# A change to a kernel

A Trainium2 kernel in Tile. Each change is traced through the code before it is run; then its result is given, and at the end why.

## The inputs

From the reference program:

~~~python
D_MODEL = 2048
BATCH = 1
SEQ = 1024
DEPTH = 1
GRID_W = 64
CTX_LEN = 256
N_MIXERS = 2
N_HEADS = 16
HEAD_DIM = D_MODEL // N_HEADS
NA_MAX_ROWS = 8
NA_COLS = 16
CONV_WIDTH = 3
N_EXPERTS = 16
EC_FACTOR = 2
D_FF_EXPERT = D_MODEL // 2
N_MOD = 6
RMS_EPS = 1e-6
NEG_INF = -1e30
N_CONV_LAYERS = (DEPTH + N_MIXERS - 1) // N_MIXERS
N_NA_LAYERS = DEPTH // N_MIXERS
kernel_name = "hybrid_shortconv_natten_ecmoe_dit"
_drawn_inputs = setup_inputs
def setup_inputs(seed: int = 0) -> dict:
    key = jax.random.key(seed)
    ks = jax.random.split(key, 20)
    D, F, E = D_MODEL, D_FF_EXPERT, N_EXPERTS
    nrm = jax.random.normal
    return {
        'x': nrm(ks[0], (BATCH, SEQ, D), jnp.float32),
        'c': nrm(ks[1], (BATCH, D), jnp.float32),
        'ctx': nrm(ks[2], (BATCH, CTX_LEN, D), jnp.float32),
        'c_ctx': nrm(ks[3], (D,), jnp.float32),
        'w_ada': nrm(ks[4], (DEPTH, D, N_MOD * D), jnp.float32) * (0.5 * D ** -0.5),
        'b_ada': nrm(ks[5], (DEPTH, N_MOD * D), jnp.float32) * 0.01,
        'norm_g': 1.0 + 0.02 * nrm(ks[6], (DEPTH, 2, D), jnp.float32),
        'conv_w_in': nrm(ks[7], (N_CONV_LAYERS, D, 3 * D), jnp.float32) * D ** -0.5,
        'conv_w': nrm(ks[8], (N_CONV_LAYERS, CONV_WIDTH, D), jnp.float32) * CONV_WIDTH ** -0.5,
        'conv_w_out': nrm(ks[9], (N_CONV_LAYERS, D, D), jnp.float32) * D ** -0.5,
        'attn_w_qkv': nrm(ks[10], (N_NA_LAYERS, D, 3 * D), jnp.float32) * D ** -0.5,
        'attn_w_out': nrm(ks[11], (N_NA_LAYERS, D, D), jnp.float32) * D ** -0.5,
        'attn_rpb': 0.1 * nrm(ks[12], (N_NA_LAYERS, N_HEADS, 2 * NA_MAX_ROWS - 1, 2 * NA_COLS - 1), jnp.float32),
        'w_router': nrm(ks[13], (DEPTH, D, E), jnp.float32) * D ** -0.5,
        'w1': nrm(ks[14], (DEPTH, E, D, F), jnp.float32) * D ** -0.5,
        'w3': nrm(ks[15], (DEPTH, E, D, F), jnp.float32) * D ** -0.5,
        'w2': nrm(ks[16], (DEPTH, E, F, D), jnp.float32) * F ** -0.5,
        'final_g': 1.0 + 0.02 * nrm(ks[17], (D,), jnp.float32),
    }
def setup_inputs(seed=0):
    import zlib
    import numpy as np
    out = dict(_drawn_inputs(seed))
    spreads = {}
    factors = {'b_ada': 3.645, 'norm_g': 3.933, 'final_g': 2.823}
    for name, (base, spread) in spreads.items():
        noise = np.random.default_rng([zlib.crc32(name.encode()), seed]).standard_normal(out[name].shape)
        drawn = base * np.exp(spread * noise) if base else spread * noise
        out[name] = __import__('jax').numpy.asarray(drawn.astype(out[name].dtype))
    for name, factor in factors.items():
        out[name] = (out[name] * factor).astype(out[name].dtype)
    return out
~~~

## The kernel

This version passes the check below. Parts that the changes do not touch are left out, as marked.

~~~python
from contextlib import ExitStack
import concourse.bass as bass
import concourse.tile as tile
from concourse import mybir
from concourse._compat import with_exitstack
F32 = mybir.dt.float32
F32R = mybir.dt.float32r
BF16 = mybir.dt.bfloat16
I32 = mybir.dt.int32
AF = mybir.ActivationFunctionType
OP = mybir.AluOpType
AX = mybir.AxisListType
P = 128
N = 1024
D = 2048
E = 16
F = 1024
CAP = 128
NC_ = N // P
KD = D // P
KF = F // P
EPS = 1e-6
NSLOT = 41
def dram(t, offset, *dims):
    return bass.AP(tensor=t.tensor, offset=t.offset + offset, ap=[list(d) for d in dims])
@with_exitstack
def hybrid_layer(ctx: ExitStack, tc: tile.TileContext, x, c, w_ada, b_ada, norm_g, w_in, w_conv, w_out,
                 w_router, w1, w3, w2, final_g, out):
    nc = tc.nc
    x = x.rearrange("b n d -> (b n) d")
    out = out.rearrange("b n d -> (b n) d")
    consts = ctx.enter_context(tc.tile_pool(name="consts", bufs=1))
    slots = ctx.enter_context(tc.tile_pool(name="slots", bufs=NSLOT))
    scratch = ctx.enter_context(tc.tile_pool(name="scratch", bufs=1, space=bass.MemoryType.DRAM))
    psum = ctx.enter_context(tc.tile_pool(name="psum", bufs=2, space=bass.MemoryType.PSUM))
    ctx.enter_context(tc.manual_schedule())
    def slot(dtype=F32, name="s"):
        return slots.tile([P, 1024], dtype, name=name, tag="s")
    def acc_bank():
        return psum.tile([P, 512], F32, name="acc", tag="acc", bufs=6)
    def tr_bank():
        return psum.tile([P, 512], F32, name="tr", tag="tr", bufs=2)
    mm = nc.tensor.matmul
    def v3(t, b=128):
        return t.rearrange("p (a b) -> p a b", b=b)
    def split(raw, hi=None, lo=None):
        hi = slot(F32R, "hi") if hi is None else hi
        lo = slot(F32R, "lo") if lo is None else lo
        nc.scalar.copy(hi, raw)
        nc.vector.tensor_sub(lo, raw, hi.bitcast(F32))
        return hi, lo
    def rsqrt(y, v, t):
        nc.vector.tensor_scalar(t.bitcast(I32), v.bitcast(I32), 1, None, op0=OP.logical_shift_right)
        nc.vector.tensor_scalar(y.bitcast(I32), t.bitcast(I32), -1.0, float(0x5F3759DF), op0=OP.mult, op1=OP.add)
        nc.vector.tensor_scalar(v, v, -0.5, None, op0=OP.mult)
        for _ in range(3):
            nc.vector.tensor_mul(t, y, y)
            nc.vector.tensor_mul(t, t, v)
            nc.vector.scalar_tensor_tensor(y, t, 1.5, y, op0=OP.add, op1=OP.mult)
    ident = consts.tile([P, P], F32, name="ident")
    iot = consts.tile([P, P], F32, name="iot")
    nc.gpsimd.iota(iot, pattern=[[1, P]], base=0, channel_multiplier=-1, allow_small_or_imprecise_dtypes=True)
    nc.vector.tensor_scalar(ident, iot, 0.0, None, op0=OP.is_equal)
    before = consts.tile([P, P], BF16, name="before")
    nc.vector.tensor_scalar(before, iot, 0.0, None, op0=OP.is_gt)
    ones_b = consts.tile([P, P], BF16, name="ones_b")
    nc.vector.memset(ones_b, 1.0)
    ones = consts.tile([P, 1], F32, name="ones")
    nc.vector.memset(ones, 1.0)
    slot_ids = iot
    nc.gpsimd.iota(slot_ids, pattern=[[1, P]], base=0, channel_multiplier=0, allow_small_or_imprecise_dtypes=True)
    work = ctx.enter_context(ExitStack())
    wp = work.enter_context(tc.tile_pool(name="work", bufs=2))
    rows = slot(name="rows")[:, :P]
    nc.scalar.dma_start(rows[0:16], dram(c, 0, [P, 16], [1, P]))
    nc.scalar.dma_start(rows[16:48], dram(norm_g, 0, [P, 32], [1, P]))
    nc.scalar.dma_start(rows[48:96], dram(w_conv, 0, [P, 48], [1, P]))
    nc.scalar.dma_start(rows[96:128], dram(b_ada, 0, [P, 32], [1, P]))
    wr = consts.tile([P, KD, E], F32, name="wr")
    nc.scalar.dma_start(wr, dram(w_router, 0, [E, P], [P * E, KD], [1, E]))
    ps = tr_bank()
    nc.tensor.transpose(ps[:, :P], rows, ident)
    cols = consts.tile([P, P], F32, name="cols")
    nc.vector.tensor_copy(cols, ps[:, :P])
    silu_c = consts.tile([P, KD], F32, name="silu_c")
# ... lines 86 to 90 left out
    def wc(i, j):
        return cols[:, 48 + 16 * i + j:49 + 16 * i + j]
    rows2 = slot(name="rows2")[:16, :P]
    nc.scalar.dma_start(rows2, dram(final_g, 0, [P, 16], [1, P]))
    ps = tr_bank()
    nc.tensor.transpose(ps[:, :16], rows2, ident[:16, :16])
    fgc = consts.tile([P, KD], F32, name="fgc")
    nc.vector.tensor_copy(fgc, ps[:, :16])
    g2c = consts.tile([P, KD], F32, name="g2c")
    def spread(dst, col, b):
        ps = tr_bank()
        for i in range(4):
            nc.tensor.transpose(ps[:, i * P:(i + 1) * P], col[:, 4 * b + i:4 * b + i + 1].to_broadcast([P, P]), ident)
        nc.scalar.copy(dst, ps)
    G1 = consts.tile([P, KD], F32, name="G1")
    S1 = consts.tile([P, KD], F32, name="S1")
    G2 = consts.tile([P, KD], F32, name="G2")
    S2 = consts.tile([P, KD], F32, name="S2")
    def w4(name):
        return wp.tile([P, 1024], F32, name=name, tag="w4", bufs=6)
    ada1_acc, ada1_raw, ada1_n = {}, {}, [0]
    def load_ada1(upto):
        while ada1_n[0] < min(upto, 32):
            i = ada1_n[0]
            g, q = divmod(i, 4)
            ada1_raw[i] = []
            for m in range(2):
                t = slot(name="wa") if m and i < 16 else w4("wa")
                nc.sync.dma_start(v3(t, 256), dram(w_ada, q * 4 * P * 6 * D + m * D + g * 256,
                                                   [6 * D, P], [P * 6 * D, 4], [1, 256]))
                ada1_raw[i].append(t)
            ada1_n[0] += 1
    def load_win(h):
        n, half = divmod(h, 2)
        j, part = divmod(n, 3)
        col = (2, 1, 0)[part] * D + j * P
        t = slot(name="wraw")
        nc.sync.dma_start(v3(t), dram(w_in, half * 8 * P * 3 * D + col, [3 * D, P], [P * 3 * D, 8], [1, P]))
        return t
    xcol = []
    for j in range(KD):
        t = slot(name="xcol")
        nc.sync.dma_start(v3(t), dram(x, j * P, [D, P], [P * D, NC_], [1, P]))
        xcol.append(t)
        if j % 2 and j < 12:
            load_ada1(j // 2 + 1)
    raws, whl = {}, {}
    hhi, hlo = [None] * KD, [None] * KD
    def win_split(h):
        whl[h] = split(raws.pop(h))
    def conv_in_mm(banks, h, k8, first, last):
        whi, wlo = whl[h]
        k = (h % 2) * 8 + k8
        ws, wl = whi[:, k8 * P:(k8 + 1) * P], wlo[:, k8 * P:(k8 + 1) * P]
        for i, (w, hh) in enumerate(((ws, hhi[k]), (ws, hlo[k]), (wl, hhi[k]))):
            for b in range(2):
                mm(banks[b], w, hh[:, b * 512:(b + 1) * 512], start=first and i == 0, stop=last and i == 2)
    banks = {}
    def conv_k(k):
        for n in range(3):
            conv_in_mm(banks[n], 2 * n + k // 8, k % 8, k == 0, k == KD - 1)
    def ada1_dve(i):
        g, q = divmod(i, 4)
        acc = ada1_acc[g]
        for kk in range(3 if q < 3 else 2):
            k = 4 * q + kk
            for m in range(2):
                w = v3(ada1_raw[i][m], 256)[:, kk]
                if k == 0:
                    nc.vector.tensor_scalar(acc[:, m], w, silu_c[:, k:k + 1], None, op0=OP.mult)
                else:
                    nc.vector.scalar_tensor_tensor(acc[:, m], w, silu_c[:, k:k + 1], acc[:, m],
                                                   op0=OP.mult, op1=OP.add)
    ada1_ps = {}
    def ada1_pe(i):
        g, q = divmod(i, 4)
        if q == 0:
            ada1_ps[g] = tr_bank()
        ps = ada1_ps[g]
        for kk in range(3 if q < 3 else 2, 4):
            k = 4 * q + kk
            for m in range(2):
                w = v3(ada1_raw[i][m], 256)[:, kk]
                for b in range(2):
                    mm(ps[:, 2 * m + b:2 * m + b + 1], w[:, b * P:(b + 1) * P], silu_c[:, k:k + 1],
                       start=q == 0 and m == 0 and b == 0, stop=False, skip_group_check=True)
    def hT(j):
        th = slot(name="hT")
        hi, lo = slot(F32R, "hi"), slot(F32R, "lo")
        nc.scalar.activation(hi, xT_t[j], AF.Identity, bias=S1[:, j:j + 1], scale=G1[:, j:j + 1])
        nc.scalar.activation(th, xT_t[j], AF.Identity, bias=S1[:, j:j + 1], scale=G1[:, j:j + 1])
        xT_t[j] = None
        hhi[j], hlo[j] = hi, lo
        return lambda: nc.vector.tensor_sub(lo, th, hi.bitcast(F32))
    ss = consts.tile([P, KD, NC_], F32, name="ss")
    xT_t = []
    def ada1_step(i):
        g, q = divmod(i, 4)
        if q == 0:
            ada1_acc[g] = wp.tile([P, 2, 256], F32, name="ada_acc")
        ada1_dve(i)
        ada1_pe(i)
        load_ada1(i + (7 if i < 12 else 4))
    def ada1_sum(g):
        acc, ps = ada1_acc.pop(g), ada1_ps[g]
        for m in range(2):
            for b in range(2):
                mm(ps[:, 2 * m + b:2 * m + b + 1], acc[:, m, b * P:(b + 1) * P], ones, start=False, stop=True,
                   skip_group_check=True)
# ... lines 200 to 218 left out
    st = consts.tile([P, 3, NC_], F32, name="st")
# ... lines 220 to 224 left out
        ps = acc_bank()
# ... lines 226 to 238 left out
    def ada1_finish(g):
        ps = ada1_ps.pop(g)
        d2 = slice(2 * g, 2 * g + 2)
        nc.vector.tensor_add(S1[:, d2], ps[:, 0:2], ba1[:, d2])
        nc.vector.tensor_add(G1[:, d2], ps[:, 2:4], ba2[:, d2])
        nc.vector.tensor_mul(G1[:, d2], G1[:, d2], ng1[:, d2])
        lo_todo.extend([hT(2 * g), hT(2 * g + 1)])
# ... lines 246 to 248 left out
    for g in range(2, 8):
        for q in range(4):
            ada1_step(4 * g + q)
            if q == 0:
                ada1_finish(g - 1)
            if q and lo_todo:
                lo_todo.pop(0)()
                if g == 2 and lo_todo and q > 1:
                    lo_todo.pop(0)()
            if q > 1:
                k = 2 * (g - 2) + q - 2
                conv_k(k)
                if k == 7:
                    for n in range(3):
                        whl.pop(2 * n)
                        raws[2 * n + 1] = load_win(2 * n + 1)
            if g == 6 and q == 0:
                for n in range(3):
                    win_split(2 * n + 1)
# ... lines 268 to 279 left out
    mods = scratch.tile([1, D], F32, name="mods")
    ada_units = [(m, q) for m in (2, 3, 4, 5) for q in range(4)]
    ada_loads = [(u, kk) for u in range(len(ada_units)) for kk in range(8)]
    ada_raw, ada_acc = {}, {}
    def ada_load(i):
        if i >= len(ada_loads):
            return
        u, kk = ada_loads[i]
        m, q = ada_units[u]
        col = m * D + q * 512
        if kk == 0:
            a = wp.tile([P, 512], F32, name="ada_acc")
            nc.gpsimd.memset(a, 0.0)
            nc.gpsimd.dma_start(a[0:1], dram(b_ada, col, [512, 1], [1, 512]))
            ada_acc[u] = a
        t = w4("ada_raw").rearrange("p (a b) -> p a b", b=512)
        nc.sync.dma_start(t, dram(w_ada, kk * 2 * P * 6 * D + col, [6 * D, P], [P * 6 * D, 2], [1, 512]))
        ada_raw[i] = t
    def ada_use(i):
        if i < 0 or i >= len(ada_loads):
            return
        u, kk = ada_loads[i]
        m, q = ada_units[u]
        t, a = ada_raw.pop(i), ada_acc[u]
        for r in range(2):
            k = 2 * kk + r
            nc.vector.scalar_tensor_tensor(a, t[:, r], silu_c[:, k:k + 1], a, op0=OP.mult, op1=OP.add)
        if kk < 7:
            return
        ps = tr_bank()
        if m == 2:
            mm(ps[0:1], ones, a, start=True, stop=True)
            row = a[0:1]
            nc.scalar.copy(row, ps[0:1])
            nc.gpsimd.dma_start(mods[:, q * 512:(q + 1) * 512], row)
        else:
            for i in range(4):
                mm(ps[:, i:i + 1], a[:, i * P:(i + 1) * P], ones, start=True, stop=True)
            s = slice(4 * q, 4 * q + 4)
            if m in (3, 5):
                nc.vector.tensor_copy((S2 if m == 3 else g2c)[:, s], ps[:, :4])
            else:
                nc.vector.scalar_tensor_tensor(G2[:, s], ps[:, :4], 1.0, ng2[:, s], op0=OP.add, op1=OP.mult)
    zd = scratch.tile([KD, P, N], F32, name="zd")
    conv = {}
    def evac(n):
        j, part = divmod(n, 3)
        bk = banks.pop(n)
        if part == 0:
            u = w4("u")
            for b in range(2):
                nc.scalar.copy(u[:, b * 512:(b + 1) * 512], bk[b])
            conv[j] = u
        elif part == 1:
            u = conv[j]
            for b in range(2):
                s = slice(b * 512, (b + 1) * 512)
                nc.vector.tensor_mul(u[:, s], bk[b], u[:, s])
            t = w4("cv")
            nc.vector.tensor_scalar(t, u, wc(1, j), None, op0=OP.mult)
            nc.vector.scalar_tensor_tensor(t[:, 1:], u[:, :N - 1], wc(0, j), t[:, 1:], op0=OP.mult, op1=OP.add)
            nc.vector.scalar_tensor_tensor(t[:, :N - 1], u[:, 1:], wc(2, j), t[:, :N - 1], op0=OP.mult, op1=OP.add)
            conv[j] = t
        else:
            t = conv.pop(j)
            for b in range(2):
                s = slice(b * 512, (b + 1) * 512)
                nc.vector.tensor_mul(t[:, s], bk[b], t[:, s])
            nc.gpsimd.dma_start(zd[j], t)
    NH = 96
    LA = 4
# ... lines 351 to 358 left out
    PARTS = ((0, 3), (3, 3), (6, 2))
# ... lines 360 to 362 left out
    def wo_load():
        i = wo_n[0]
        if i >= len(wo_seq):
            return
        pt, q, kp = wo_seq[i]
        t = slot(name="woraw")
        nc.sync.dma_start(v3(t, 512), dram(w_out, 2 * kp * P * D + q * 512, [D, P], [P * D, 2], [1, 512]))
        wraw[i] = t
        wo_n[0] += 1
    def wo_split():
        i = wo_n[1]
        if i >= len(wo_seq):
            return
        wo[wo_seq[i]] = split(wraw.pop(i))
        wo_n[1] += 1
    def zk(pt):
        return 1024 // (PARTS[pt][1] * P)
    def z_load(pt, i):
        c0, n = PARTS[pt]
        t = slot(name="zraw")[:, :zk(pt) * n * P]
        nc.sync.dma_start(v3(t, n * P), zd[i * zk(pt):(i + 1) * zk(pt), :, c0 * P:(c0 + n) * P]
                          .rearrange("k p t -> p k t"))
        zraw[pt, i] = t
    def z_split(pt, i):
        raw = zraw.pop((pt, i))
        w = zk(pt) * PARTS[pt][1] * P
        zhl[pt, i] = split(raw, slot(F32R, "hi")[:, :w], slot(F32R, "lo")[:, :w])
    def x_load(pt, q):
        c0, n = PARTS[pt]
        xq_t[pt, q] = []
        for i in range(0, n, 2):
            m = min(2, n - i)
            t = slot(name="xq")[:, :m * 512]
            nc.sync.dma_start(v3(t, 512), dram(x, (c0 + i) * P * D + q * 512, [D, P], [P * D, m], [1, 512]))
            xq_t[pt, q].append(t)
    pre = []
    for kp in range(7):
        pre.append((lambda kp=kp: z_load(0, kp)))
# ... lines 401 to 408 left out
    LAST = NH - 2
# ... lines 410 to 412 left out
    for h in range(6, NH):
# ... lines 414 to 416 left out
        for _ in range(2):
# ... lines 418 to 424 left out
        for k8 in range(8):
            conv_in_mm(banks[n], h, k8, half == 0 and k8 == 0, half == 1 and k8 == 7)
            if h >= LAST:
                for _ in range(2):
                    if pre:
                        pre.pop(0)()
        whl.pop(h)
        if half:
            evac(n)
    while pre:
        pre.pop(0)()
    z_load(0, 7)
    work.close()
    mp = ctx.enter_context(tc.tile_pool(name="moe", bufs=2))
    p2 = ctx.enter_context(ExitStack())
    ext = ctx.enter_context(tc.tile_pool(name="ext", bufs=2))
    big = p2.enter_context(tc.tile_pool(name="big", bufs=2))
    wrp = consts.tile([P, KD, E], F32, name="wrp")
    nc.vector.tensor_tensor(wrp, wr, G2[:, :, None].to_broadcast([P, KD, E]), op=OP.mult)
    ps = tr_bank()
    for k in range(KD):
        mm(ps[:, :E], S2[:, k:k + 1].to_broadcast([P, P]), wr[:, k], start=k == 0, stop=k == KD - 1)
    rbias = consts.tile([P, E], F32, name="rbias")
    nc.vector.tensor_copy(rbias, ps[:, :E])
    g1b = big.tile([P, D], F32, name="g1b", bufs=1)
    nc.gpsimd.dma_start(g1b, mods[:, :].to_broadcast([P, D]))
    x1d = [scratch.tile([N, 1024], F32, name=f"x1d{i}") for i in range(2)]
    accd = [scratch.tile([N, 1024], F32, name=f"accd{i}") for i in range(2)]
    def out_mm(bank, pt, i, q, k):
        kz, n = zk(pt), PARTS[pt][1]
        zh, zl = zhl[pt, k // kz]
        wh, wl = wo[pt, q, k // 2]
        zs = slice((k % kz) * n * P + i * P, (k % kz) * n * P + (i + 1) * P)
        ws = slice((k % 2) * 512, (k % 2 + 1) * 512)
        mm(bank, zh[:, zs], wh[:, ws], start=k == 0, stop=False)
        mm(bank, zh[:, zs], wl[:, ws], start=False, stop=False)
        mm(bank, zl[:, zs], wh[:, ws], start=False, stop=k == KD - 1)
    ss2 = consts.tile([P, NC_, 4], F32, name="ss2")
    r2 = consts.tile([P, NC_], F32, name="r2")
    aff = consts.tile([P, NC_, E], F32, name="aff")
    lg = consts.tile([P, 3, E], F32, name="lg")
    sm = consts.tile([P, 4, 4], F32, name="sm")
    lbank = {}
    def part_of(ch):
        pt = 0 if ch < 3 else 1 if ch < 6 else 2
        return pt, ch - PARTS[pt][0]
    def xblock(ch, q):
        pt, i = part_of(ch)
        return xq_t[pt, q][i // 2][:, (i % 2) * 512:(i % 2 + 1) * 512]
    def out_evac(bank, ch, q):
        t = big.tile([P, 512], F32, name="tmp")
        nc.vector.tensor_mul(t, bank, g1b[:, q * 512:(q + 1) * 512])
        xq = xblock(ch, q)
        nc.vector.tensor_add(xq, t, xq)
    def out_square(ch, q):
        t = big.tile([P, 512], F32, name="tmp")
        nc.scalar.activation(t, xblock(ch, q), AF.Square, accum_out=ss2[:, ch, q:q + 1])
    def x1_store(pt, q):
        c0, n = PARTS[pt]
        for dst in (x1d, accd):
            for i in range(0, n, 2):
                m = min(2, n - i)
                r0 = (c0 + i) * P
                nc.gpsimd.dma_start(dst[q // 2][r0:r0 + m * P, (q % 2) * 512:(q % 2 + 1) * 512]
                                    .rearrange("(c p) d -> p c d", p=P),
                                    v3(xq_t[pt, q][i // 2], 512))
    def out_transpose(ch, q):
        xq = xblock(ch, q)
        ps = tr_bank()
        for i in range(4):
            nc.tensor.transpose(ps[:, i * P:(i + 1) * P], xq[:, i * P:(i + 1) * P], ident)
        xT = big.tile([P, 512], F32, name="x1T")
        nc.scalar.copy(xT, ps)
        return xT
    def out_logits(ch, q, xT):
        pt, i0 = part_of(ch)
        if pt not in lbank:
            lbank[pt] = acc_bank()
        for i in range(4):
            k = 4 * q + i
            mm(lbank[pt][:, i0 * E:(i0 + 1) * E], xT[:, i * P:(i + 1) * P], wrp[:, k],
               start=i0 == 0 and k == 0, stop=k == KD - 1, skip_group_check=True)
    log_todo = []
    def router_step():
        if log_todo:
            out_logits(*log_todo.pop(0))
        if todo:
            t = todo.pop(0)
            log_todo.append((*t, out_transpose(*t)))
    warm = consts.tile([P, 1], F32, name="warm")
    def rms2(pt):
        c0, n = PARTS[pt]
        v, t = sm[:, 0, :n], sm[:, 1, :n]
        nc.vector.tensor_reduce(v, ss2[:, c0:c0 + n], axis=AX.X, op=OP.add)
        nc.vector.tensor_scalar(v, v, 1.0 / D, EPS, op0=OP.mult, op1=OP.add)
        rsqrt(r2[:, c0:c0 + n], v, t)
        nc.scalar.activation(warm, ones, AF.Exp)
    def softmax(pt):
        c0, n = PARTS[pt]
        r = r2[:, c0:c0 + n, None].to_broadcast([P, n, E])
        l3 = lg[:, :n]
        a = aff[:, c0:c0 + n]
        m, d = sm[:, 2, :n], sm[:, 3, :n]
        nc.vector.tensor_mul(l3, lbank[pt][:, :n * E].rearrange("p (c e) -> p c e", e=E), r)
        nc.vector.tensor_add(l3, l3, rbias[:, None, :].to_broadcast([P, n, E]))
        nc.vector.tensor_reduce(m, l3, axis=AX.X, op=OP.max)
        nc.vector.tensor_sub(l3, l3, m[:, :, None].to_broadcast([P, n, E]))
        nc.scalar.activation(l3, l3, AF.Exp)
        nc.vector.tensor_reduce(d, l3, axis=AX.X, op=OP.add)
        nc.vector.reciprocal(d, d)
        nc.vector.tensor_mul(a, l3, d[:, :, None].to_broadcast([P, n, E]))
    best = {}
    def top_rounds(pt):
        c0, n = PARTS[pt]
        w = (n + (pt > 0)) * P
        def start():
            cand = slot(name="cand")
            best[pt] = slot(name="best")
            if pt:
                nc.scalar.copy(cand[:E, n * P:w], best[pt - 1][:E, :P])
            ps = tr_bank()
            for i in range(n):
                nc.tensor.transpose(ps[:E, i * P:(i + 1) * P], aff[:, c0 + i], ident)
            nc.scalar.copy(cand[:E, :n * P], ps[:E, :n * P])
            best[pt, 0] = cand
        def one(r):
            m8, cand = best[pt][:E, 8 * r:8 * r + 8], best[pt, 0][:E, :w]
            nc.vector.max(m8, cand)
            if r < CAP // 8 - 1:
                nc.vector.match_replace(cand, m8, cand, -1.0)
        return [start] + [lambda r=r: one(r) for r in range(CAP // 8)]
    def wo_ready(key):
        while key not in wo:
            wo_load()
            wo_split()
    todo = []
    h2 = {}
    def out_part(pt, hooks):
        c0, n = PARTS[pt]
        kz = zk(pt)
        for q in range(4):
# ... lines 566 to 571 left out
            for k in range(KD):
                if k % 2 == 0:
                    if pt == 0 and q == 0 and k == 14:
                        z_split(0, 7)
                    wo_ready((pt, q, k // 2))
# ... lines 577 to 584 left out
                if k % 2 == 1:
                    wo.pop((pt, q, k // 2))
                if q == 3 and k % kz == kz - 1:
                    zhl.pop((pt, k // kz))
                    if pt < 2:
                        nn = KD // zk(pt + 1)
                        while nz[0] < nn and nz[0] * (KD // kz) <= (k // kz) * nn:
                            if nz[0] > nz[1]:
                                z_split(pt + 1, nz[1])
                                nz[1] += 1
                            z_load(pt + 1, nz[0])
                            nz[0] += 1
                for f in hooks.get((q, k), ()):
                    f()
            if q == 3 and pt < 2:
                while nz[1] < KD // zk(pt + 1):
                    z_split(pt + 1, nz[1])
                    nz[1] += 1
            if pt == 2 and q == 3:
                out_evac(bk[0], c0, q)
                t0 = out_transpose(c0, q)
# ... lines 606 to 616 left out
    def up_chunks(e):
        for k in range(KD):
            for w in (w1, w3):
                chunks.append((w, e * D * F + k * P * F, F, k in (NAT if e else NAT0)))
    def down_chunks(e):
        for hf in range(2):
            for k in range(KF):
                chunks.append((w2, e * F * D + k * P * D + hf * 1024, D, False))
    NAT = (1, 3, 5, 7)
# ... lines 626 to 631 left out
    def is_nat(i):
        return chunks[i][3]
# ... lines 634 to 636 left out
    def c_load(pool=None):
        i = nload[0]
        if i >= len(chunks):
            return
        src, off, stride, _ = chunks[i]
        t = pool.tile([P, 1024], F32, name="craw", tag="e") if pool else slot(name="craw")
        nc.sync.dma_start(t, dram(src, off, [stride, P], [1, 1024]))
        craw[i] = t
        nload[0] += 1
    def c_split():
        i = nsplit[0]
        if i >= len(chunks):
            return
        if not is_nat(i):
            chl[i] = split(craw.pop(i))
        nsplit[0] += 1
    rows_e, rank_ps, rank_n = {}, {}, {}
    def rank_rows(e, c0, c1):
        if c0 == 0:
            rows_e[e] = slot(name="arow")
        for b in range(c0 // 4, (c1 + 3) // 4):
            lo, hi = max(c0, 4 * b), min(c1, 4 * b + 4)
            ps = tr_bank()
            for ch in range(lo, hi):
                nc.tensor.transpose(ps[:, (ch - 4 * b) * P:(ch - 4 * b + 1) * P],
                                    aff[:, ch, e:e + 1].to_broadcast([P, P]), ident)
            nc.scalar.copy(rows_e[e][:, lo * P:hi * P], ps[:, (lo - 4 * b) * P:(hi - 4 * b) * P])
    def rank_part(e, src, t0, t1):
        if e not in rank_ps:
            rank_ps[e] = acc_bank()
            rank_n[e] = 0
        ps, row = rank_ps[e], rows_e[e]
        a = aff[:, src, e:e + 1]
        g = mp.tile([P, N + P], BF16, name="cmp")
        m = min(max(src + 1, t0), t1)
        if m > t0:
            nc.vector.tensor_scalar(g[:, t0 * P:m * P], row[:, t0 * P:m * P], a, None, op0=OP.is_lt)
        if t1 > m:
            nc.vector.tensor_scalar(g[:, m * P:t1 * P], row[:, m * P:t1 * P], a, None, op0=OP.is_le)
        own = t0 <= src < t1
        if own:
            nc.vector.scalar_tensor_tensor(g[:, N:], row[:, src * P:(src + 1) * P], a, before,
                                           op0=OP.is_equal, op1=OP.mult)
        todo_mm = [(t, g[:, t * P:(t + 1) * P]) for t in range(t0, t1)]
        if own:
            todo_mm.append((src, g[:, N:]))
        def count():
            for t, w in todo_mm:
                mm(ps[:, t:t + 1], w, ones_b[:, :1], start=rank_n[e] == 0, stop=True, skip_group_check=True)
                rank_n[e] += 1
        rank_todo.append(count)
    rank_todo = []
    def rank_flush():
        while rank_todo:
            rank_todo.pop(0)()
    K0, K1, K, SL = 5, 22, 20, 3
    K2, NR0 = 8, 3
    def prefetch(n, limit):
        for _ in range(n):
            if nload[0] < limit:
                c_load()
    out_part(0, {})
    hooks = {(0, 1): [lambda: rms2(0)], (0, 12): [lambda: softmax(0)]}
    for q in range(3):
        hooks[q, 13] = [lambda: prefetch(2, K0)]
    for i, f in enumerate(top_rounds(0)):
        hooks.setdefault((1 + i // 8, 2 * (i % 8)), []).append(f)
    out_part(1, hooks)
    hooks = {(0, 1): [lambda: rms2(1)], (0, 12): [lambda: softmax(1)], (1, 0): [lambda: rank_rows(0, 0, 6)]}
    for c_ in range(6):
        hooks.setdefault((1, 2 * c_ + 2), []).append(lambda c_=c_: rank_part(0, c_, 0, 6))
        hooks.setdefault((1, 2 * c_ + 4), []).insert(0, rank_flush)
    for i, f in enumerate(top_rounds(1)):
        hooks.setdefault((2 + i // 9, 1 + i % 9), []).append(f)
    hooks[0, 15] = [lambda: c_load(ext), lambda: c_load(ext)]
    for q in range(4):
        for k in range(1, 16, 2):
            hooks.setdefault((q, k), []).append(lambda q=q, k=k: prefetch(1 if k % 4 == 3 else q // 3,
                                                                         K1 + max(0, 2 * (4 * q + k // 4 - 12))))
    aux = consts.tile([P, NC_, E, 6], F32R, name="aux")
    tok = consts.tile([P, NC_], F32, name="tok")
    nc.gpsimd.iota(tok, pattern=[[P, NC_]], base=0, channel_multiplier=1, allow_small_or_imprecise_dtypes=True)
    for i in (0, 5):
        nc.gpsimd.tensor_copy(aux[:, :, :, i], tok[:, :, None].to_broadcast([P, NC_, E]))
    def aux_put(i, v):
        nc.gpsimd.tensor_copy(aux[:, :, :, i], v)
        nc.gpsimd.tensor_tensor(aux[:, :, :, i + 1], v, aux[:, :, :, i].bitcast(F32), op=OP.subtract)
    out_part(2, hooks)
    rms2(2)
    while log_todo:
        out_logits(*log_todo.pop(0))
    softmax(2)
    aux_put(3, r2[:, :, None].to_broadcast([P, NC_, E]))
    aux_put(1, aff)
    while nload[0] < K1 + K2:
        c_load()
    thrb = consts.tile([P, E], F32, name="thrb")
    ge = consts.tile([P, 2, NC_, E], BF16, name="ge")
    need = consts.tile([P, E], F32, name="need")
    sel = consts.tile([P, NC_, E], F32, name="sel")
    pos_all = consts.tile([P, NC_, E], F32, name="pos_all")
    def place_1():
        ps = tr_bank()
        nc.tensor.transpose(ps[:, :E], best[2][:E, CAP - 1:CAP].to_broadcast([E, P]), ident[:E, :E])
        nc.vector.tensor_copy(thrb, ps[:, :E])
        tb = thrb[:, None, :].to_broadcast([P, NC_, E])
        nc.vector.tensor_tensor(ge[:, 0], aff, tb, op=OP.is_gt)
        nc.vector.tensor_tensor(ge[:, 1], aff, tb, op=OP.is_equal)
    def place_2():
        pt = tr_bank()
        for k in range(NC_):
            mm(pt[:, :E], ones_b, ge[:, 0, k], start=k == 0, stop=k == NC_ - 1)
        nc.vector.tensor_scalar(need, pt[:, :E], -1.0, float(CAP), op0=OP.mult, op1=OP.add)
        pf = tr_bank()
        pf4 = pf[:, :2 * NC_ * E].rearrange("p (m c e) -> p m c e", m=2, c=NC_)
        for m in range(2):
            mm(pf4[:, m], before, ge[:, m], start=True, stop=False)
            for t in range(1, NC_):
                mm(pf4[:, m, t:], ones_b, ge[:, m, :NC_ - t], start=False, stop=t == NC_ - 1)
        nb = need[:, None, :].to_broadcast([P, NC_, E])
        nc.vector.tensor_tensor(sel, pf4[:, 1], nb, op=OP.is_lt)
        nc.vector.tensor_mul(sel, sel, ge[:, 1])
# ... lines 759 to 764 left out
    def select(e):
        if e == 0:
            pos = rank_ps.pop(e)[:, :NC_]
        else:
            pos = pos_all[:, :, e]
        oh = slot(F32R, "oh")
        oh_t[e] = oh
        ps = tr_bank()
        for b in range(2):
            nc.vector.tensor_tensor(v3(oh)[:, 4 * b:4 * b + 4], slot_ids[:, None, :].to_broadcast([P, 4, P]),
                                    pos[:, 4 * b:4 * b + 4, None].to_broadcast([P, 4, P]), op=OP.is_equal)
            for k in range(4 * b, 4 * b + 4):
                mm(ps[:, :6], oh[:, k * P:(k + 1) * P], aux[:, k, e], start=k == 0, stop=k == NC_ - 1)
        inf = mp.tile([P, 4], F32, name="inf", bufs=4)
        idx = mp.tile([P, 1], I32, name="idx", bufs=4)
        nc.vector.tensor_copy(idx, ps[:, 0:1])
        nc.vector.tensor_copy(inf[:, 0:2], ps[:, 2:5:2])
        nc.vector.tensor_add(inf[:, 2:4], ps[:, 1:4:2], inf[:, 0:2])
        info[e] = (inf, idx)
    def half_rows(name):
        return fin.tile([P, 1024], F32, name=name, tag="e")
    def gather(e):
        idx = info[e][1]
        xg[e] = [half_rows("xg") for _ in range(2)]
        for hf in range(2):
            nc.gpsimd.indirect_dma_start(out=xg[e][hf], out_offset=None, in_=x1d[hf][:, :],
                                         in_offset=bass.IndirectOffsetOnAxis(ap=idx[:, :1], axis=0))
    def gathered(e, hf):
        g = xg[e][hf]
        if e:
            nc.scalar.activation(g, g, AF.Copy, scale=info[e][0][:, 3:4])
        else:
            nc.vector.tensor_scalar(g, g, info[e][0][:, 3:4], None, op0=OP.mult)
    xe = {}
    def xe_part(e, b, quick=False):
        if b == 0:
            xe[e] = []
        if b % 2 == 0:
            xe[e].append([slot(name="xe"), slot(F32R, "hi"), slot(F32R, "lo")])
        t, hi, lo = xe[e][b // 2]
        g = xg[e][b // 2]
        ps = tr_bank()
        for i in range(4):
            k = (4 * b + i) % 8
            nc.tensor.transpose(ps[:, i * P:(i + 1) * P], g[:, k * P:(k + 1) * P], ident)
        if quick:
            for i in range(5):
                if i < 4:
                    k = 4 * b + i
                    s = slice((k % 8) * P, (k % 8 + 1) * P)
                    nc.vector.tensor_scalar(t[:, s], ps[:, i * P:(i + 1) * P], G2[:, k:k + 1], S2[:, k:k + 1],
                                            op0=OP.mult, op1=OP.add)
                    nc.scalar.copy(hi[:, s], t[:, s])
                if i:
                    k = 4 * b + i - 1
# ... lines 820 to 829 left out
    def use_chunk(i, banks, sf, sh, sl, first, last):
        if is_nat(i):
            w = craw.pop(i)
            for b in range(2):
                mm(banks[b], sf, w[:, b * 512:(b + 1) * 512], start=first, stop=last)
            return
        wh, wl = chl.pop(i)
        for w, a, f, l in ((wh, sh, first, False), (wl, sh, False, False), (wh, sl, False, last)):
            for b in range(2):
                mm(banks[b], a, w[:, b * 512:(b + 1) * 512], start=f, stop=l)
    hmid, hT2 = {}, {}
    def gate_up(e, ab, ub):
        hm = slot(name="hm")
        for b in range(2):
            s = slice(b * 512, (b + 1) * 512)
            nc.scalar.activation(hm[:, s], ab[b], AF.Silu)
            nc.vector.tensor_mul(hm[:, s], ub[b], hm[:, s])
        hmid[e] = hm
    def hid_part(e, b):
        if b == 0:
            hT2[e] = (slot(F32R, "hh"), slot(F32R, "hl"))
        hh, hl = hT2[e]
        hm = hmid[e]
        ps = tr_bank()
        for i in range(4):
            nc.tensor.transpose(ps[:, i * P:(i + 1) * P], hm[:, (4 * b + i) * P:(4 * b + i + 1) * P], ident)
        s = slice(b * 512, (b + 1) * 512)
        nc.scalar.copy(hh[:, s], ps)
        nc.vector.tensor_sub(hl[:, s], ps, hh[:, s].bitcast(F32))
    step = [0]
    def kcap(i):
        return 30 if i < 32 else 24 if i < 64 else K
    def next_chunk():
        i = step[0]
        step[0] += 1
        while nsplit[0] <= min(i + SL, len(chunks) - 1):
            c_split()
        for _ in range(2):
            if nload[0] - i < kcap(i):
                c_load()
        return i
    def seg_up(e, hooks):
        ab = [acc_bank() for _ in range(2)]
        ub = [acc_bank() for _ in range(2)]
        for k in range(KD):
            t, xh, xl = xe[e][k // 8]
            s = slice((k % 8) * P, (k % 8 + 1) * P)
            for bk in (ab, ub):
                use_chunk(next_chunk(), bk, t[:, s], xh[:, s], xl[:, s], k == 0, k == KD - 1)
            for f in hooks.get(k, ()):
                f()
        xe.pop(e)
        gate_up(e, ab, ub)
    def seg_down(e, hooks, emit):
        hh, hl = hT2[e]
        for hf in range(2):
            yb = [acc_bank() for _ in range(2)]
            for k in range(KF):
                s = slice(k * P, (k + 1) * P)
                use_chunk(next_chunk(), yb, None, hh[:, s], hl[:, s], k == 0, k == KF - 1)
                for f in hooks.get(8 * hf + k, ()):
                    f()
            emit(hf, yb)
        hT2.pop(e)
    def y_evac(e, hf, yb):
        y = half_rows("y")
        for b in range(2):
            s = slice(b * 512, (b + 1) * 512)
            nc.vector.scalar_tensor_tensor(y[:, s], yb[b], info[e][0][:, 2:3], g2b[hf][:, s], op0=OP.mult, op1=OP.mult)
        return y
    def down_scatter(e, hooks):
        def emit(hf, yb):
            y = y_evac(e, hf, yb)
            nc.gpsimd.indirect_dma_start(out=accd[hf][:, :],
                                         out_offset=bass.IndirectOffsetOnAxis(ap=info[e][1][:, :1], axis=0),
                                         in_=y, in_offset=None, compute_op=OP.add)
        seg_down(e, hooks, emit)
    rank_rows(0, 6, 8)
    for c_ in (6, 7, 0, 1, 2, 3, 4, 5):
        rank_part(0, c_, 0 if c_ > 5 else 6, 8)
        rank_flush()
    select(0)
    p2.close()
    fin = ctx.enter_context(tc.tile_pool(name="fin", bufs=4))
    gather(0)
    rounds = top_rounds(2)
    for _ in range(SL):
        c_split()
    for _ in range(NR0):
        rounds.pop(0)()
    for _ in range(2):
        c_load(fin)
    gathered(0, 0)
    xe_part(0, 0, True)
    def up_hooks(e):
        h = {k: [] for k in range(KD)}
        if e < E:
            h[8] += [lambda: select(e), lambda: gather(e)]
            h[14] += [lambda: gathered(e, 0), lambda: gathered(e, 1)]
        return h
# ... lines 930 to 933 left out
    for i, f in enumerate(rounds):
        h[i * 9 // len(rounds)].append(f)
    h[9].append(place_1)
    h[10].append(place_2)
    h[11] += [lambda: select(1), lambda: gather(1)]
    h[15] += [lambda: gathered(1, 0), lambda: gathered(1, 1)]
    seg_up(0, h)
    for b in range(4):
        xe_part(1, b)
    h = up_hooks(2)
    h[2].append(lambda: hid_part(0, 0))
    h[3].append(lambda: hid_part(0, 1))
    g2b = [ext.tile([P, 1024], F32, name="g2b", tag="e") for _ in range(2)]
    for b in range(4):
        h[8 + b].append(lambda b=b: spread(g2b[b // 2][:, (b % 2) * 512:(b % 2 + 1) * 512], g2c, b))
    seg_up(1, h)
    for e in range(E - 2):
        h = {k: [] for k in range(16)}
        h[3].append(lambda: hid_part(e + 1, 0))
        h[4].append(lambda: hid_part(e + 1, 1))
        for b in range(4):
            h[7 + 2 * b].append(lambda b=b: xe_part(e + 2, b))
        down_scatter(e, h)
        seg_up(e + 2, up_hooks(e + 3))
    L = E - 1
    oht = slot(F32R, "oht")
    h = {k: [] for k in range(16)}
    h[3].append(lambda: hid_part(L, 0))
    h[4].append(lambda: hid_part(L, 1))
    def oht_part(b):
        ps = tr_bank()
        for i in range(4):
            nc.tensor.transpose(ps[:, i * P:(i + 1) * P], oh_t[L][:, (4 * b + i) * P:(4 * b + i + 1) * P].bitcast(F32), ident)
        nc.scalar.copy(oht[:, b * 512:(b + 1) * 512], ps)
    fg = [slot(name="fg") for _ in range(2)]
    h[6].append(lambda: oht_part(0))
    h[7].append(lambda: oht_part(1))
# ... lines 971 to 974 left out
    def res_load(ch):
        res[ch] = [slot(name="fin") for _ in range(2)]
        for hf in range(2):
            nc.sync.dma_start(res[ch][hf], accd[hf][ch * P:(ch + 1) * P, :])
    sf = consts.tile([P, NC_, 8], F32, name="sf")
    yhl = {}
    def combine(ch, hf):
# ... lines 982 to 989 left out
        for b in range(2):
            s = slice(b * 512, (b + 1) * 512)
            nc.vector.tensor_add(t[:, s], bk[b], t[:, s])
        sq = slot(name="sq")
        nc.scalar.activation(sq, t, AF.Square, accum_out=sf[:, ch, hf:hf + 1])
    def last_emit(hf, yb):
        yhl[hf] = split(y_evac(L, hf, yb))
# ... lines 997 to 1021 left out
_INS = ["x", "c", "w_ada", "b_ada", "norm_g", "conv_w_in", "conv_w", "conv_w_out", "w_router", "w1", "w3", "w2",
        "final_g"]
def kernel(**inputs):
# ... lines 1025 to 1029 left out
    for name in _INS:
        a = np.ascontiguousarray(inputs[name])
        arrays[name] = a
        args.append(nc.dram_tensor(name, a.shape, mybir.dt.from_np(a.dtype), kind="ExternalInput").ap())
    o = nc.dram_tensor("out", (1, N, D), F32, kind="ExternalOutput").ap()
# ... lines 1035 to 1039 left out
~~~

## The check

Each version is built for the chip and then run in the instruction-level simulator with its race detector on. The run must end, and the outputs must be finite and agree with the reference within bounds. A version can fail by a data race, a semaphore race, a deadlock, NaN or inf, wrong values, a read of memory that it has not written, or a refusal by the build. The simulator fills memory that was never written with NaN and refuses most reads of bytes that still belong to an earlier tile. Tile gives a tile its slot at its first write; tiles of one tag take their slots in the order in which the code first writes them, while other ready work may be reordered; a deadlock over slots is found when the kernel is built.

## Change 1, to the kernel above

~~~diff
--- before.py
+++ after.py
@@ -20,7 +20,7 @@
 KD = D // P
 KF = F // P
 EPS = 1e-6
-NSLOT = 41
+NSLOT = 46
 def dram(t, offset, *dims):
     return bass.AP(tensor=t.tensor, offset=t.offset + offset, ap=[list(d) for d in dims])
 @with_exitstack
@@ -106,8 +106,6 @@
     S1 = consts.tile([P, KD], F32, name="S1")
     G2 = consts.tile([P, KD], F32, name="G2")
     S2 = consts.tile([P, KD], F32, name="S2")
-    def w4(name):
-        return wp.tile([P, 1024], F32, name=name, tag="w4", bufs=6)
     ada1_acc, ada1_raw, ada1_n = {}, {}, [0]
     def load_ada1(upto):
         while ada1_n[0] < min(upto, 32):
@@ -115,7 +113,7 @@
             g, q = divmod(i, 4)
             ada1_raw[i] = []
             for m in range(2):
-                t = slot(name="wa") if m and i < 16 else w4("wa")
+                t = slot(name="wa")
                 nc.sync.dma_start(v3(t, 256), dram(w_ada, q * 4 * P * 6 * D + m * D + g * 256,
                                                    [6 * D, P], [P * 6 * D, 4], [1, 256]))
                 ada1_raw[i].append(t)
@@ -292,7 +290,7 @@
             nc.gpsimd.memset(a, 0.0)
             nc.gpsimd.dma_start(a[0:1], dram(b_ada, col, [512, 1], [1, 512]))
             ada_acc[u] = a
-        t = w4("ada_raw").rearrange("p (a b) -> p a b", b=512)
+        t = slot(name="ada_raw").rearrange("p (a b) -> p a b", b=512)
         nc.sync.dma_start(t, dram(w_ada, kk * 2 * P * 6 * D + col, [6 * D, P], [P * 6 * D, 2], [1, 512]))
         ada_raw[i] = t
     def ada_use(i):
@@ -326,7 +324,7 @@
         j, part = divmod(n, 3)
         bk = banks.pop(n)
         if part == 0:
-            u = w4("u")
+            u = slot(name="u")
             for b in range(2):
                 nc.scalar.copy(u[:, b * 512:(b + 1) * 512], bk[b])
             conv[j] = u
@@ -335,7 +333,7 @@
             for b in range(2):
                 s = slice(b * 512, (b + 1) * 512)
                 nc.vector.tensor_mul(u[:, s], bk[b], u[:, s])
-            t = w4("cv")
+            t = slot(name="cv")
             nc.vector.tensor_scalar(t, u, wc(1, j), None, op0=OP.mult)
             nc.vector.scalar_tensor_tensor(t[:, 1:], u[:, :N - 1], wc(0, j), t[:, 1:], op0=OP.mult, op1=OP.add)
             nc.vector.scalar_tensor_tensor(t[:, :N - 1], u[:, 1:], wc(2, j), t[:, :N - 1], op0=OP.mult, op1=OP.add)
@@ -437,7 +435,6 @@
     work.close()
     mp = ctx.enter_context(tc.tile_pool(name="moe", bufs=2))
     p2 = ctx.enter_context(ExitStack())
-    ext = ctx.enter_context(tc.tile_pool(name="ext", bufs=2))
     big = p2.enter_context(tc.tile_pool(name="big", bufs=2))
     wrp = consts.tile([P, KD, E], F32, name="wrp")
     nc.vector.tensor_tensor(wrp, wr, G2[:, :, None].to_broadcast([P, KD, E]), op=OP.mult)
@@ -446,8 +443,9 @@
         mm(ps[:, :E], S2[:, k:k + 1].to_broadcast([P, P]), wr[:, k], start=k == 0, stop=k == KD - 1)
     rbias = consts.tile([P, E], F32, name="rbias")
     nc.vector.tensor_copy(rbias, ps[:, :E])
-    g1b = big.tile([P, D], F32, name="g1b", bufs=1)
-    nc.gpsimd.dma_start(g1b, mods[:, :].to_broadcast([P, D]))
+    g1b = [slot(name="g1b") for _ in range(2)]
+    for i in range(2):
+        nc.gpsimd.dma_start(g1b[i], mods[:, i * 1024:(i + 1) * 1024].to_broadcast([P, 1024]))
     x1d = [scratch.tile([N, 1024], F32, name=f"x1d{i}") for i in range(2)]
     accd = [scratch.tile([N, 1024], F32, name=f"accd{i}") for i in range(2)]
     def out_mm(bank, pt, i, q, k):
@@ -473,7 +471,7 @@
         return xq_t[pt, q][i // 2][:, (i % 2) * 512:(i % 2 + 1) * 512]
     def out_evac(bank, ch, q):
         t = big.tile([P, 512], F32, name="tmp")
-        nc.vector.tensor_mul(t, bank, g1b[:, q * 512:(q + 1) * 512])
+        nc.vector.tensor_mul(t, bank, g1b[q // 2][:, (q % 2) * 512:(q % 2 + 1) * 512])
         xq = xblock(ch, q)
         nc.vector.tensor_add(xq, t, xq)
     def out_square(ch, q):
@@ -538,17 +536,17 @@
         c0, n = PARTS[pt]
         w = (n + (pt > 0)) * P
         def start():
-            cand = slot(name="cand")
-            best[pt] = slot(name="best")
+            cand = mp.tile([E, 512], F32, name="cand", bufs=1)
+            best[pt] = mp.tile([E, P], F32, name="best")
             if pt:
-                nc.scalar.copy(cand[:E, n * P:w], best[pt - 1][:E, :P])
+                nc.scalar.copy(cand[:, n * P:w], best[pt - 1])
             ps = tr_bank()
             for i in range(n):
                 nc.tensor.transpose(ps[:E, i * P:(i + 1) * P], aff[:, c0 + i], ident)
-            nc.scalar.copy(cand[:E, :n * P], ps[:E, :n * P])
+            nc.scalar.copy(cand[:, :n * P], ps[:E, :n * P])
             best[pt, 0] = cand
         def one(r):
-            m8, cand = best[pt][:E, 8 * r:8 * r + 8], best[pt, 0][:E, :w]
+            m8, cand = best[pt][:, 8 * r:8 * r + 8], best[pt, 0][:, :w]
             nc.vector.max(m8, cand)
             if r < CAP // 8 - 1:
                 nc.vector.match_replace(cand, m8, cand, -1.0)
@@ -667,7 +665,7 @@
             rank_n[e] = 0
         ps, row = rank_ps[e], rows_e[e]
         a = aff[:, src, e:e + 1]
-        g = mp.tile([P, N + P], BF16, name="cmp")
+        g = slots.tile([P, 2048], BF16, name="cmp", tag="s")
         m = min(max(src + 1, t0), t1)
         if m > t0:
             nc.vector.tensor_scalar(g[:, t0 * P:m * P], row[:, t0 * P:m * P], a, None, op0=OP.is_lt)
@@ -675,11 +673,11 @@
             nc.vector.tensor_scalar(g[:, m * P:t1 * P], row[:, m * P:t1 * P], a, None, op0=OP.is_le)
         own = t0 <= src < t1
         if own:
-            nc.vector.scalar_tensor_tensor(g[:, N:], row[:, src * P:(src + 1) * P], a, before,
+            nc.vector.scalar_tensor_tensor(g[:, N:N + P], row[:, src * P:(src + 1) * P], a, before,
                                            op0=OP.is_equal, op1=OP.mult)
         todo_mm = [(t, g[:, t * P:(t + 1) * P]) for t in range(t0, t1)]
         if own:
-            todo_mm.append((src, g[:, N:]))
+            todo_mm.append((src, g[:, N:N + P]))
         def count():
             for t, w in todo_mm:
                 mm(ps[:, t:t + 1], w, ones_b[:, :1], start=rank_n[e] == 0, stop=True, skip_group_check=True)
@@ -708,7 +706,6 @@
         hooks.setdefault((1, 2 * c_ + 4), []).insert(0, rank_flush)
     for i, f in enumerate(top_rounds(1)):
         hooks.setdefault((2 + i // 9, 1 + i % 9), []).append(f)
-    hooks[0, 15] = [lambda: c_load(ext), lambda: c_load(ext)]
     for q in range(4):
         for k in range(1, 16, 2):
             hooks.setdefault((q, k), []).append(lambda q=q, k=k: prefetch(1 if k % 4 == 3 else q // 3,
@@ -737,7 +734,7 @@
     pos_all = consts.tile([P, NC_, E], F32, name="pos_all")
     def place_1():
         ps = tr_bank()
-        nc.tensor.transpose(ps[:, :E], best[2][:E, CAP - 1:CAP].to_broadcast([E, P]), ident[:E, :E])
+        nc.tensor.transpose(ps[:, :E], best[2][:, CAP - 1:CAP].to_broadcast([E, P]), ident[:E, :E])
         nc.vector.tensor_copy(thrb, ps[:, :E])
         tb = thrb[:, None, :].to_broadcast([P, NC_, E])
         nc.vector.tensor_tensor(ge[:, 0], aff, tb, op=OP.is_gt)
@@ -782,7 +779,7 @@
         nc.vector.tensor_add(inf[:, 2:4], ps[:, 1:4:2], inf[:, 0:2])
         info[e] = (inf, idx)
     def half_rows(name):
-        return fin.tile([P, 1024], F32, name=name, tag="e")
+        return slot(name=name)
     def gather(e):
         idx = info[e][1]
         xg[e] = [half_rows("xg") for _ in range(2)]
@@ -910,7 +907,7 @@
         rank_flush()
     select(0)
     p2.close()
-    fin = ctx.enter_context(tc.tile_pool(name="fin", bufs=4))
+    fin = ctx.enter_context(tc.tile_pool(name="fin", bufs=2))
     gather(0)
     rounds = top_rounds(2)
     for _ in range(SL):
@@ -943,7 +940,7 @@
     h = up_hooks(2)
     h[2].append(lambda: hid_part(0, 0))
     h[3].append(lambda: hid_part(0, 1))
-    g2b = [ext.tile([P, 1024], F32, name="g2b", tag="e") for _ in range(2)]
+    g2b = [fin.tile([P, 1024], F32, name="g2b", tag="e") for _ in range(2)]
     for b in range(4):
         h[8 + b].append(lambda b=b: spread(g2b[b // 2][:, (b % 2) * 512:(b % 2 + 1) * 512], g2c, b))
     seg_up(1, h)
~~~

### Trace

**Step 1. The diff, hunk by hunk.**
- `NSLOT` goes from 41 to 46, so tag "s" holds 46 × 4096 bytes per partition.
- `w4` (tag "w4", 6 × 4096) is gone. "wa", "ada_raw", "u" and "cv" become `slot(...)`.
- Pool `ext` is gone, and the hook `hooks[0, 15]` with its two `c_load(ext)` goes too.
- `g1b` becomes two slots of [P, 1024], filled by two gpsimd DMAs and read in `out_evac`.
- `cand` and `best` move from slots to pool `mp` as [E, 512] (bufs 1) and [E, P] (bufs 2). `place_1` reads the new `best`.
- `cmp` moves from `mp` to tag "s" as [P, 2048] BF16. The `g[:, N:]` slices become `g[:, N:N + P]`.
- `half_rows` ("xg", "y") returns a slot.
- `fin` drops from 4 to 2 buffers, and `g2b` moves from `ext` to `fin`.

**Step 2. Does it fit?** Printed `consts` tiles, padded to 32 bytes, add up as follows.
- ident 512, iot 512, before 256, ones_b 256, ones 32, wr 1024, cols 512: 3104.
- silu_c, fgc, g2c, G1, S1, G2, S2 at 64 each: 3552. ss 512, st 96: 4160.
- wrp 1024, rbias 64, ss2 128, r2 32, aff 512, lg 192, sm 64, warm 32: 6208.
- aux 3072, tok 32, thrb 64, ge 512, need 64, sel 512, pos_all 512, sf 256: 11232.

Slots take 188416. In the MoE phase `mp` is cand 2048 + best 1024 + inf 128 + idx 128 = 3328, and `big` is tmp 4096 + x1T 4096 = 8192. The sum is 211168. The Trainium skill's SBUF page gives 224 KiB active less a 16 KiB descriptor scratch, or about 212992, leaving about 1824 bytes. `fin` at 2 × 4096 takes over the 8192 that `p2.close()` frees, so the later phase has the same sum. The work phase is 188416 + 4096 (ada_acc) + 11232 = 203744. Unprinted lines could hold further small tiles; the printed ones fit.

**Step 3. Does the merged tag deadlock in the ada1 phase?** Tiles of one tag take slots in first-write order, so a blocked "wa" load would now hold back a later "lo" or "hi". A live count in code order that stays within the 46 slots rules a deadlock out.
- Before the transposes: 16 xcol, then six `load_ada1` units of two tiles, 28. Three win tiles, raw or split, bring it to about 34.
- g = 2, q = 0 (i = 8), taking the unprinted `finish(0)` to have run as the four `lo_todo` entries imply: units 9 to 14 hold 12, xT 12, hi 4, th 4, split win 6: 38.
- i = 10: unit 10 is freed, unit 16 loaded; each `lo` replaces a `th`. Still 38. The old code asked for 7 w4 tiles here and stalled the sync queue; the new one does not stall.
- g = 3: `load_ada1(i + 4)` loads nothing until i = 15, so the units shrink to three.
- g = 6, q = 0: xT 4, hi 12, th 2, lo 10, units 6, split win 6: 40, with one raw in transit.
- g = 7, q = 0: xT 2, hi 14, lo 12, th 2, win 6, units 6: 42.
All are below 46, so each load finds room without any later instruction.

**Step 4. The conv loop, h = 6 to 95.** `hhi` and `hlo` hold 32. The old 41 left 9 for win tiles, which matches `LA = 4`: two split pairs (4), three raws and the pair being split (2). The six w4 buffers held u/cv and ada_raw. At most two conv tiles live together, inside `evac` part 1, and that comes after `whl.pop(h)`. There the count is 32 + 2 + 4 + 2 plus ada_raw; with four ada_raw it is 44. During the matmuls one conv tile lives: 32 + 9 + 1 + 4 = 46. That just fits, but the load distances stand in left-out lines 414 to 424, so this is not proved from the text. By the last pair the 128 ada loads are spent if two go per iteration, and `hhi[k]` frees up as `pre` loads z tiles.

**Step 5. g1b.** Who fills it before `out_evac`? `g1b[i]` comes from `mods[:, i*1024:(i+1)*1024]`. The read `g1b[q // 2][:, (q % 2) * 512:...]` maps q = 0 to columns 0-511 of tile 0, q = 1 to 512-1023, and q = 3 to 512-1023 of tile 1, equal to the old q*512. Both halves are fully written, and `mods` is a tile, so its writes are ordered ahead of the read. This also costs two slots through all of `out_part`.

**Step 6. Slots in out_part.** Part 0 adds only g1b: at most 41 + 2. Part 1 adds g1b and drops cand and best. Part 2 adds g1b 2 and one or two cmp (each `rank_flush`, put in by `insert(0, ...)`, precedes the next `rank_part`), and drops cand and up to two best. Chunk loads there: 5, then 20 loads by `prefetch`, giving 25, the same number in slots as before; the limits never bind. The `while nload[0] < K1 + K2` loop then loads 5 to reach 30. No overflow follows.

**Step 7. cand and best.** part 0 w = 384, part 1 w = 512, part 2 w = 384, all within 512. `cand[:, n * P:w]` and `cand[:, :n * P]` cover exactly the `:w` that `max` reads. Sixteen rounds of 8 fill all 128 columns of best. With bufs 1, cand of part 1 is written after part 0's rounds, which run in the previous `out_part`. `best[2]` takes `best[0]`'s buffer, last read by `start` of part 1.

**Step 8. cmp.** 2048 BF16 are 4096 bytes, a slot exactly. Columns read are t0*P to t1*P, all written by `is_lt` or `is_le`, and N to N+P, written when `own`. Columns past 1152 are never read, so stale bytes do no harm.

**Step 9. MoE phase.** After `c_load(fin)` twice, chunks 30 and 31 sit in `fin` and 30 in slots.
- At i = 3: units 3 to 32 less two in fin are 28; at most four splits add 4: 32. xe 6, xg 2: 40, plus transit.
- At k = 11: oh 1 and xg 2 on top of 38 is 41, plus a split in transit.
- At i = 31: 29 or 30 units, 4 splits, xe 6, xg 2, hm 1: about 43.
- Middle (i ≥ 64, `kcap` 20): 20 + 4 + 6 + 4 hT + 2 xg + y stays under 40.
- End: y adds at most two to what fitted in 41.

**Step 10. fin reuse by g2b.** Are chunks 30 and 31 gone before `spread` writes? They are used in `seg_up(0)`; g2b is first written in hook 8 of `seg_up(1)`. Two buffers, two tiles, held to the end, with no later fin request. `y_evac` first reads g2b in `down_scatter(0)`, after `seg_up(1)` with all four spreads.

**Step 11. Weighing.** No printed line gives a fault. The riskiest points are the slot count in the conv loop (46 by estimate) and the 1824 spare bytes, both partly hidden. A failure would be a slot deadlock or a refusal for space. The riskiest new access is `g1b[q // 2]`, closed by the two DMAs that fill both halves. The forecast is a pass.

Verdict before the run: it passes the check (chance of passing: 74 in 100).

### Result

The version passed the check.

## Why change 1 passed

A near version was refused by the build:

~~~text
ValueError: Not enough space for pool "big" with 8 kb per partition, max_allocated=0 in MemoryType.SB. There was 5.125 kb per partition left
  Pool allocated at kernel.py:438
  line 1033, in kernel: hybrid_layer(tc, *args, o)
~~~

From that version to this one:

~~~diff
--- before.py
+++ after.py
@@ -666,5 +666,5 @@
         ps, row = rank_ps[e], rows_e[e]
         a = aff[:, src, e:e + 1]
-        g = mp.tile([P, N + P], BF16, name="cmp")
+        g = slots.tile([P, 2048], BF16, name="cmp", tag="s")
         m = min(max(src + 1, t0), t1)
         if m > t0:
@@ -674,9 +674,9 @@
         own = t0 <= src < t1
         if own:
-            nc.vector.scalar_tensor_tensor(g[:, N:], row[:, src * P:(src + 1) * P], a, before,
+            nc.vector.scalar_tensor_tensor(g[:, N:N + P], row[:, src * P:(src + 1) * P], a, before,
                                            op0=OP.is_equal, op1=OP.mult)
         todo_mm = [(t, g[:, t * P:(t + 1) * P]) for t in range(t0, t1)]
         if own:
-            todo_mm.append((src, g[:, N:]))
+            todo_mm.append((src, g[:, N:N + P]))
         def count():
             for t, w in todo_mm:
~~~

Space at pool `big` was the place where this change could most easily have broken. `NSLOT = 46` adds five slots, 20480 bytes per partition. Against that the change drops `ext` (8192), takes `g1b` out of `big` (8192) and takes `cmp` out of `mp`, while `cand` and `best` add 2048 + 1024 to `mp`.

The near version differs only in `g = mp.tile([P, N + P], BF16, name="cmp")` and the two `g[:, N:]` slices that go with it. That tile is 1152 × 2 = 2304 bytes, and `mp` has `bufs=2`, so it costs 4608. Its message gives 5.125 KiB (5248 bytes) left where `big` needs 8 KiB (8192), a shortfall of 2944. Moving `cmp` to tag "s" returns 4608, so 9856 is left and `big` fits with 1664 to spare.

The rule, that a pool must fit the bytes left when it is allocated, comes from the message. The sizes come from the code.

The move is sound because 2048 BF16 elements are 4096 bytes, exactly one slot, and `g[:, N:N + P]` keeps the last operand 128 columns wide where `g[:, N:]` would now take 1024. The added demand on tag "s" is brief: in the hooks `rank_flush` is inserted at the front, and later it follows each `rank_part`.

On a chip. No chip run of this version is shown, and a pass in the simulator leaves that open.

The trace in hindsight. The forecast was right. Step 2 decided it: its 211168 bytes recount correctly, and it leaves `cmp` out of `mp`, though it does not name that 4608 as what makes `big` fit.

Step 11 is false in "the 1824 spare bytes": the message gives 5248 + 4608 - 8192 = 1664. The missing 160 lie outside the printed tiles.

Step 4 rested on left-out lines and a guess of four `ada_raw` tiles; its 46 of 46 stays unproved as a count, but the pass shows that the conv loop does not deadlock over slots. Step 3 leaned on an unprinted finish of group 0. The slot counts of steps 6 and 9 are estimates that the pass supports.

To carry over. When a change enlarges one pool and shrinks others, add up in bytes, buffers included, every pool open at the next allocation; one double-buffered scratch tile left in its old pool can decide whether the build accepts it.
